# A change to a kernel

A Trainium2 kernel in Tile for eight cores. Each change is traced through the code before it is run; then its result is given, and at the end why.

## The inputs

From the reference program:

~~~python
D_MODEL = 1024
BATCH = 1
SEQ = 512
DEPTH = 2
HEAD_DIM = 64
ROPE_THETA = 10000.0
NORM_EPS = 1e-6
NEG = -1e30
BRANCH_W = D_MODEL // 2
N_BRANCH = 4
NSA_HEADS = BRANCH_W // HEAD_DIM
NSA_KV = 2
NSA_R = NSA_HEADS // NSA_KV
CMP_LEN = 32
CMP_STRIDE = 16
CMP_HIDDEN = 256
SEL_LEN = 64
SEL_TOPK = 16
NSA_WINDOW = 512
SEL_Q_CHUNK = 32
FORCE_BONUS = 1e3
SWA_HEADS = BRANCH_W // HEAD_DIM
SWA_KV = 2
SWA_R = SWA_HEADS // SWA_KV
SWA_WINDOW = 128
Q_BLOCK = 128
CONV_CH = BRANCH_W
CONV_WIDTH = 31
POOL_CH = BRANCH_W
POOL_WINDOWS = (2, 4, 8, 16)
POOL_GROUPS = 4
POOL_GROUP_CH = POOL_CH // POOL_GROUPS
D_FF = ((8 * D_MODEL // 3) + 127) // 128 * 128
FFN_CONV_WIDTH = 3
IN_SIZES = (
    NSA_HEADS * HEAD_DIM,
    3 * 2 * NSA_KV * HEAD_DIM,
    3 * NSA_HEADS,
    SWA_HEADS * HEAD_DIM,
    2 * SWA_KV * HEAD_DIM,
    2 * CONV_CH,
    POOL_CH,
)
IN_COLS = sum(IN_SIZES)
kernel_name = "hybrid_nsa_conformer_pool_swa_block"
_drawn_inputs = setup_float32
def setup_float32(seed: int = 0) -> dict:
    key = jax.random.key(0)
    ks = jax.random.split(key, 24)
    f32 = jnp.float32
    L = DEPTH
    def nrm(k, shape, scale):
        return jax.random.normal(k, shape, f32) * scale
    return {
        "x": nrm(ks[0], (BATCH, SEQ, D_MODEL), 1.0),
        "norm_mix_pre": 1.0 + nrm(ks[1], (L, D_MODEL), 0.05),
        "norm_mix_post": 1.0 + nrm(ks[2], (L, D_MODEL), 0.05),
        "norm_ffn_pre": 1.0 + nrm(ks[3], (L, D_MODEL), 0.05),
        "norm_ffn_post": 1.0 + nrm(ks[4], (L, D_MODEL), 0.05),
        "w_in": nrm(ks[5], (L, D_MODEL, IN_COLS), D_MODEL ** -0.5),
        "nsa_cmp_pos": nrm(ks[6], (L, 2, CMP_LEN, HEAD_DIM), 0.1),
        "nsa_cmp_w1": nrm(ks[7], (L, 2, CMP_LEN * HEAD_DIM, CMP_HIDDEN), (CMP_LEN * HEAD_DIM) ** -0.5),
        "nsa_cmp_w2": nrm(ks[8], (L, 2, CMP_HIDDEN, HEAD_DIM), CMP_HIDDEN ** -0.5),
        "swa_sinks": nrm(ks[9], (L, SWA_HEADS), 0.5),
        "conv_w": nrm(ks[10], (L, CONV_WIDTH, CONV_CH), CONV_WIDTH ** -0.5),
        "conv_b": nrm(ks[11], (L, CONV_CH), 0.01),
        "conv_ln_g": 1.0 + nrm(ks[12], (L, CONV_CH), 0.05),
        "conv_ln_b": nrm(ks[13], (L, CONV_CH), 0.01),
        "pool_w": nrm(ks[14], (L, POOL_GROUPS, POOL_GROUP_CH, POOL_GROUP_CH), POOL_GROUP_CH ** -0.5),
        "pool_scale": 1.0 + nrm(ks[15], (L, POOL_CH), 0.1),
        "w_branch": nrm(ks[16], (L, N_BRANCH, BRANCH_W, D_MODEL), BRANCH_W ** -0.5),
        "w_gate": nrm(ks[17], (L, D_MODEL, N_BRANCH * D_MODEL), D_MODEL ** -0.5),
        "w_o": nrm(ks[18], (L, D_MODEL, D_MODEL), D_MODEL ** -0.5),
        "ffn_w_up": nrm(ks[19], (L, D_MODEL, 2 * D_FF), D_MODEL ** -0.5),
        "ffn_conv_w": nrm(ks[20], (L, FFN_CONV_WIDTH, 2 * D_FF), FFN_CONV_WIDTH ** -0.5),
        "ffn_conv_b": nrm(ks[21], (L, 2 * D_FF), 0.01),
        "ffn_w_down": nrm(ks[22], (L, D_FF, D_MODEL), D_FF ** -0.5),
    }
def setup_float32(seed=0):
    import zlib
    import numpy as np
    out = dict(_drawn_inputs(seed))
    spreads = {}
    factors = {'swa_sinks': 7.055, 'conv_b': 4.637, 'conv_ln_b': 8.0, 'ffn_conv_b': 4.932}
    for name, (base, spread) in spreads.items():
        noise = np.random.default_rng([zlib.crc32(name.encode()), seed]).standard_normal(out[name].shape)
        drawn = base * np.exp(spread * noise) if base else spread * noise
        out[name] = jnp.asarray(drawn.astype(out[name].dtype))
    for name, factor in factors.items():
        out[name] = (out[name] * factor).astype(out[name].dtype)
    return out
def setup_inputs():
    return {k: jnp.asarray(v).astype(jnp.bfloat16) for k, v in setup_float32(0).items()}
~~~

## The kernel

This version passes the check below. Parts that the changes do not touch are left out, as marked.

~~~python
from contextlib import ExitStack
import numpy as np
import ml_dtypes
from concourse import mybir
import concourse.bass as bass
BF = mybir.dt.bfloat16
F32 = mybir.dt.float32
I32 = mybir.dt.int32
AF = mybir.ActivationFunctionType
ALU = mybir.AluOpType
AX = mybir.AxisListType
G8 = [list(range(8))]
# ... lines 13 to 31 left out
def _tables():
# ... lines 33 to 37 left out
    C = np.concatenate([C64, C64], 0)
    S = np.concatenate([S64, S64], 0)
    rope = np.stack([C * 0.125, C, S * 0.125, S], 1)
    ident = np.eye(128)
# ... lines 42 to 72 left out
    for h in range(8):
        gsel[h, :, [h, 8 + h, 16 + h]] = 0.5
# ... lines 75 to 81 stand in the diff
        self.tags = {}
        self.last = 0.0
    def op(self, eng, outs, ins, cost, lat=100.0):
        t = self.clk[eng]
        for a in ins:
            t = max(t, self.ready.get(a.name, 0.0))
        for a in outs:
# ... lines 89 to 100 stand in the diff
class PlannedEngine:
    def __init__(self, eng, key, plan):
        self._eng, self._key, self._plan = eng, key, plan
    def __getattr__(self, name):
# ... lines 105 to 107 left out
        key, plan = self._key, self._plan
        def call(*args, **kw):
            outs = [kw[k] for k in ("out", "accum_out") if kw.get(k) is not None]
            rest = [a for a in args if isinstance(a, bass.AP)]
            if "out" not in kw and rest:
                outs.append(rest.pop(0))
            ins = rest + [v for k, v in kw.items() if isinstance(v, bass.AP) and k not in ("out", "accum_out")]
            n = outs[0].free_size()
            if name == "tensor_reduce" or name == "reduce_sum" or name == "reduce_max":
                n = ins[0].free_size()
            if name == "dma_start":
# ... lines 119 to 125 stand in the diff
                psum = any(a.space == bass.MemoryType.PSUM for a in outs[:1] + ins)
                wide = psum or any(a.dtype == F32 and a.free_size() > 4 for a in outs[:1] + ins)
# ... lines 128 to 133 left out
                plan.op(key, outs, ins, c if key == "DVE" else 2 * c)
            return fn(*args, **kw)
        return call
class Planned:
    def __init__(self, nc, plan):
        self._nc = nc
        self.vector = PlannedEngine(nc.vector, "DVE", plan)
        self.scalar = PlannedEngine(nc.scalar, "ACT", plan)
        self.gpsimd = PlannedEngine(nc.gpsimd, "POOL", plan)
        self.sync = PlannedEngine(nc.sync, "DMA", plan)
    def __getattr__(self, name):
        return getattr(self._nc, name)
def kernel(tc, ins, outs):
    real_nc = tc.nc
    plan = Plan()
# ... lines 149 to 160 left out
    with es:
        cst = es.enter_context(tc.sbuf_pool(name="cst", bufs=1))
        wp = es.enter_context(tc.sbuf_pool(name="wp", bufs=1))
        ap = es.enter_context(tc.sbuf_pool(name="ap", bufs=1))
        hp = es.enter_context(tc.sbuf_pool(name="hp", bufs=2))
        tp = es.enter_context(tc.sbuf_pool(name="tp", bufs=2))
        pp = es.enter_context(tc.psum_pool(name="pp", bufs=1))
        def ps_mm(shape=(128, 256), dt=F32):
            t = pp.tile(list(shape), dt, name="mm", tag="mm", bufs=7)
# ... lines 170 to 182 left out
        W = {}
        held = {}
        def wtile(shape, dt, name, tag=None):
            tag = tag or name
            t = wp.tile(shape, dt, name=name, tag=tag)
            plan.reuse(t, held.get(tag))
            held[tag] = t
            return t
        xf = wtile([128, 4, 1024], BF, name="xf", tag="wu")
        nc.sync.dma_start(out=xf[:, 0:2], in_=ins["x"][0, 0:256, :].rearrange("(i p) d -> p i d", p=128))
        xr = wtile([32, 2, 1024], BF, name="xr", tag="wd")
        ca = cst.tile([128, 256], BF, name="ca")
        nc.sync.dma_start(out=ca[:], in_=ca_d[:, :])
        ident = ca[:, 0:128]
        ones = ca[:, 128:256]
# ... lines 198 to 203 stand in the diff
            g64 = (sp_pid // 4) * 64
# ... lines 205 to 257 stand in the diff
        perm = cb[:, 0:128]
        mdiag = cb[:, 128:256]
        mprev = cb[:, 256:384]
        iddup = cb[:, 384:448]
        prow = cst.tile([16, 2, 128], BF, name="prow")
        nc.gpsimd.dma_start(out=prow[:], in_=ins["nsa_cmp_pos"].rearrange("l o (i a) d -> i (l o) (a d)", a=2))
        nc.gpsimd.dma_start(out=crow[0:31, :, 1], in_=ins["conv_w"].rearrange("l r c -> r l c"))
        nc.gpsimd.dma_start(out=crow[0:30, :, 0], in_=ins["conv_w"][:, 1:31].rearrange("l r c -> r l c"))
        for j, nm in enumerate(("conv_b", "conv_ln_g", "conv_ln_b", "pool_scale")):
            nc.gpsimd.dma_start(out=crow[31 + j:32 + j], in_=ins[nm][:, :].unsqueeze(0).unsqueeze(2).to_broadcast([1, 2, 2, 64]))
        nc.gpsimd.dma_start(out=cb[:], in_=cb_d[:, :])
        rope = cst.tile([128, 4, 512], BF, name="rope")
        nc.gpsimd.dma_start(out=rope[:], in_=rope_d[:, :, :])
        idf = cst.tile([128, 128], F32, name="idf")
        nc.gpsimd.dma_start(out=idf[:], in_=idf_d[:, :])
        cmask = cst.tile([128, 2, 4, 32], F32, name="cmask")
        nc.gpsimd.dma_start(out=cmask[:], in_=cm_d[:, :].rearrange("p (a i n) -> p a i n", a=2, i=4))
        band = cst.tile([128, 3, 128], BF, name="band")
# ... lines 276 to 293 left out
        def newton(v, n, name):
# ... lines 295 to 297 left out
            for _ in range(2):
# ... lines 299 to 303 left out
        def mm(out, lhsT, rhs, start, stop, share=1, **kw):
            n = rhs.free_size() * (4 if rhs.dtype == F32 else 1)
            plan.op("PE", [out], [lhsT, rhs], max(27.0, n / 1.95 / share), 150.0)
            _i = nc.tensor.matmul(out, lhsT=lhsT, rhs=rhs, start=start, stop=stop, **kw)
            SEGL.append((_i.ins.name, plan.clk["PE"]))
        def tr(out, in_, idn):
            n = in_.shape[0] * (4 if in_.dtype == F32 else 1)
            plan.op("PE", [out], [in_, idn], max(27.0, n / 1.95), 150.0)
            _i = nc.tensor.transpose(out, in_, idn)
            SEGL.append((_i.ins.name, plan.clk["PE"]))
        def sig(name):
            EV[name] = plan.last
# ... lines 316 to 323 stand in the diff
        def run():
            while threads:
                best = None
                now = plan.clk["PE"]
# ... lines 328 to 336 left out
                t = best[1]
# ... lines 338 to 344 stand in the diff
                _fr = t[3].gi_frame
                _c0 = plan.clk["PE"]
# ... lines 347 to 349 left out
                _lab = _f.__name__ + str([_f.gi_frame.f_locals.get(x) for x in ("l", "h")])+str(_f.gi_frame.f_lineno)
                try:
                    y = next(t[3])
# ... lines 353 to 355 left out
                print("\nSEG", _lab.replace(" ", ""), round(_c0), round(plan.clk["PE"] - _c0), SEGL[0][0] if SEGL else "-", SEGL[-1][0] if SEGL else "-", round(plan.last), str(y).replace(" ", ""), {k: round(v) for k, v in plan.clk.items()} , flush=True)
# ... lines 357 to 363 stand in the diff
                c_.remote_dma_broadcast_einops(dst, src, remote_sem=recv, **kw)
                c_.wait_inc(recv, 16, acquire=[dst])
            t = max(plan.ready.get(src.name, 0.0) + 1000.0, plan.clk["DMA"]) + dst.nbytes() / 360.0
            plan.clk["DMA"] = t
            plan.ready[dst.name] = t + 900.0
            plan.last = max(plan.last, t + 900.0)
# ... lines 370 to 377 left out
        def norm_send(kind, l, h, name, ev):
            x = xT[h]
# ... lines 380 to 382 left out
            nc.vector.tensor_tensor(xg[:], x[:], gvec(kind, l), ALU.mult)
            yield DEP
# ... lines 385 to 391 stand in the diff
        def resid(ps, kind, l, h, eps):
# ... lines 393 to 395 left out
            nc.vector.tensor_tensor(mg[:], ps[:], gvec(kind, l), ALU.mult)
            yield DEP
# ... lines 398 to 400 left out
            nc.vector.tensor_tensor(xT[h][:], xT[h][:], mr[:], ALU.add)
            yield DEP
        hall = {}
        xT = [cst.tile([128, 8, 32], F32, name=f"xT{h}") for h in range(2)]
        sqj = wtile([128, 2, 1024], BF, name="sqj", tag="wb")
        xn = wtile([128, 4, 1024], BF, name="xn", tag="wo")
        def norm_all(h):
# ... lines 408 to 411 left out
            rs = newton(ss, 2, "rs")
# ... lines 413 to 419 stand in the diff
                    tr(px[:, k], xn[:, 2 * h + i, k * 128:(k + 1) * 128], ident)
                nc.vector.tensor_tensor(hl[:].rearrange("p k r t -> p k (r t)")[:, :, i * 128:(i + 1) * 128], px[:],
                                        gn[:, :, 0].unsqueeze(2).to_broadcast([128, 8, 128]), ALU.mult)
                yield NOW
            hall["hall", 0, h] = hl
            sig(f"hall0{h}")
        def load_x():
            yield "c00"
            for h in range(2):
                px = ps_mm([128, 8, 32], BF)
                for k in range(8):
# ... lines 431 to 438 stand in the diff
        lnp = cst.tile([128, 2, 2], F32, name="lnp")
        snk = cst.tile([128, 2, 2], F32, name="snk")
        def consts():
            pc2 = ps_sm([128, 2, 16], BF)
            for l in range(2):
                nc.tensor.transpose(pc2[:, l], prow[:, l], ident[0:16, 0:16])
            nc.vector.tensor_copy(ppos[:], pc2[:])
            pc = ps_sm([128, 2, 36], BF)
            for l in range(2):
                nc.tensor.transpose(pc[:, l, 0:35], crow[:, l].rearrange("r a c -> r (a c)"), ident[0:35, 0:35])
# ... lines 449 to 452 left out
            diag1(0)
        blk2 = cst.tile([128, 2], BF, name="blk2")
# ... lines 455 to 476 left out
        def diag1(l):
            cdiag = wtile([128, 16, 64], BF, name="cdiag", tag="cdiag")
            nc.vector.scalar_tensor_tensor(
                cdiag[:], iddup.unsqueeze(1).to_broadcast([128, 16, 64]), 0.5,
                cpar[:, l, 0:32:2].unsqueeze(2).to_broadcast([128, 16, 64]), ALU.mult, ALU.mult)
            W[l, "cdiag"] = cdiag
        def diag2(l):
            fdiag = wtile([128, 6, 3, 128], BF, name="fdiag", tag="fdiag")
            for t in range(6):
                sz = 128 if t < 4 else 96
                for j in range(3):
                    nc.gpsimd.tensor_scalar(fdiag[0:sz, t, j, 0:sz], ident[0:sz, 0:sz], fpar[0:sz, t, l, j:j + 1], None, ALU.mult)
            W[l, "fdiag"] = fdiag
        def flat(t, k):
            return t[:, k].rearrange("p r t -> p (r t)")
        def M(l, h):
# ... lines 493 to 495 left out
            Wt, w1 = W[l, "W"], W[l, "w1"]
# ... lines 497 to 587 left out
        def C(l, h):
# ... lines 589 to 592 left out
            w2, xal, qs = W[l, "w2"], W[l, h, "xal"], W[l, h, "qs"]
            nc.vector.tensor_copy(hsel[:, :, 16 * h:16 * h + 16], xal[:, bass.ds(dv_g * 4, 4), 4:12].bitcast(BF))
            sig(f"hs{l}{h}")
            yield DEP
            pk = ps_mm([128, 2, 64])
            for ht in range(2):
                mm(pk[0:64, 0, 0:32], w2[:, 0, ht], hsel[:, ht], ht == 0, ht == 1)
            for ht in range(2):
                mm(pk[0:32, 1, :], hsel[:, 2 + ht], w2[:, 1, ht], ht == 0, ht == 1)
            nc.vector.tensor_scalar(kcT[0:64, h], pk[0:64, 0, 0:32], 0.5, None, ALU.mult)
            nc.vector.tensor_scalar(vc[0:32, h], pk[0:32, 1, :], 0.5, None, ALU.mult)
            yield DEP
# ... lines 605 to 610 left out
            nc.vector.reduce_max(cmx[:], scm[:], axis=AX.X)
            nc.vector.tensor_tensor(scm[:], scm[:], cmx[:].unsqueeze(2).to_broadcast([128, 2, 32]), ALU.subtract)
# ... lines 613 to 619 stand in the diff
            yield DEP
            ptc = ps_mm([32, 2, 128], BF)
            for i in range(2):
                tr(ptc[:, i], pcb[:, i], ident)
            nc.vector.tensor_copy(pcT[0:32, h], ptc[:])
            W[l, h, "cmp"] = csum
            sig(f"cmp{l}{h}")
        def A(l, h):
# ... lines 628 to 630 left out
            Wt = W[l, "W"]
            hh = hall["hall", l, h]
# ... lines 633 to 635 left out
            for j in range(2):
                for k in range(8):
                    mm(pqk[:, j], Wt[:, k, j * 128:(j + 1) * 128], flat(hh, k), k == 0, k == 7)
                yield NOW
# ... lines 640 to 643 left out
            W[l, h, "qs"] = qs
            sig(f"q{l}{h}")
            def rope_in(src, n, ti):
                t1 = tp.tile([128, n, 256], BF, name=f"t1{n}")
                nc.vector.tensor_tensor(t1[:], src, rope[:, ti:ti + n, ts], ALU.mult)
                t2 = tp.tile([128, n, 256], BF, name=f"t2{n}")
                nc.vector.tensor_tensor(t2[:], src, rope[:, 2 + ti:2 + ti + n, ts], ALU.mult)
                return t1, t2
            def rope_mm(t1, t2, n):
                pr_ = ps_mm([128, n, 256])
                mm(pr_[:], ident, t1[:], True, False)
                mm(pr_[:], perm, t2[:], False, True)
# ... lines 656 to 662 stand in the diff
                for k in range(8):
                    mm(pt[:], flat(hh, k)[:, i2 * 128:(i2 + 1) * 128], Wt[:, k, 512:856], k == 0, k == 7)
                nc.scalar.activation(vtok[:, i], pt[:, 0:320], AF.Copy)
                nc.scalar.activation(gat[:, i2], pt[:, 320:344], AF.Tanh, scale=0.5)
                yield NOW
                if i2 == 0:
                    pr_ = rope_mm(*rk, 1)
                    nc.scalar.activation(kwr[:, ts], pr_[:, 0], AF.Copy)
                    pr_ = rope_mm(*rq, 2)
# ... lines 672 to 678 stand in the diff
            yield DEP
            st = {}
            def scores(i2):
# ... lines 682 to 690 stand in the diff
                    mm(S[:, 0:n], qr[:, qi], kk[:, 0:n], True, False)
                    mm(S[:, i * 128:n], ident, mdiag, False, True)
                    if h:
                        nc.vector.tensor_reduce(nm[:, b:b + 1], S[:, 0:n], axis=AX.X, op=ALU.max, negate=True)
                        nc.scalar.activation(P[:, b, 0:n], S[:, 0:n], AF.Exp, bias=nm[:, b:b + 1], accum_out=sm[:, b:b + 1])
                if h == 0:
                    nc.vector.tensor_reduce(nm[:], S2[:, :, 0:n], axis=AX.X, op=ALU.max, negate=True)
                    for b in range(2):
                        nc.scalar.activation(P[:, b, 0:n], S2[:, b, 0:n], AF.Exp, bias=nm[:, b:b + 1], accum_out=sm[:, b:b + 1])
                nd = 1 if i == 0 else 2
                j0 = i + 1 - nd
                Sd = ps_mm([128, 2, 128])
                mm(Sd[:, 0:nd], qr[:, qi], kdr[:, j0 * 128:n], True, False)
# ... lines 704 to 715 stand in the diff
            def transposes(i2):
                i, nd, j0, sm, P, Pd = st[i2]
                PT = ps_mm([128, 2, 4, 128], BF)
# ... lines 719 to 730 stand in the diff
            def values(i2):
                csum = W[l, h, "cmp"]
                i, nd, j0, sm, P, Pd, PTs, PTds = st[i2]
                o = ps_mm([128, 4, 64])
                for b in range(2):
                    for j in range(i + 1):
                        mm(o[:, b], PTs[:, b, j], vtok[:, j, b * 64:(b + 1) * 64], j == 0, j == i)
                for j in range(nd):
# ... lines 739 to 749 stand in the diff
                os_ = st[i2, "os"]
                py = ps_mm([64, 2, 128])
                for b in range(3):
                    mm(py[:, 0], os_[:, b], ident, b == 0, b == 2)
                mm(py[:, 1], os_[:, 3], ident, True, True)
                nc.scalar.activation(yad[:, :, i2 * 128:(i2 + 1) * 128], py[:], AF.Copy)
            scores(0)
            yield NOW
# ... lines 758 to 763 left out
                if i:
                    mm(oo, vtok[:, i - 1, 192:320], band[:, 2], False, True)
# ... lines 766 to 771 stand in the diff
            W[l, h, "ybc"] = ybc
            sig(f"pool{l}{h}")
            yield DEP
            transposes(0)
            yield DEP
# ... lines 777 to 779 left out
            yield DEP
            values(1)
            outs_t(0)
            yield DEP
            outs_t(1)
            ad = hp.tile([128, 4, 2, 256], BF, name="ball_ad")
            bcast(ad[:].rearrange("p k n f -> p k (n f)"), yad[:].rearrange("p n f -> p (n f)"), h, repeat="R (p k) f -> S (R p) k f", sizes={"k": 4})
            W[l, h, "ad"] = ad
# ... lines 788 to 793 stand in the diff
            for n2 in ((2, 1), (0, 3)):
                pgt = ps_mm([128, 2, 256])
                for j, n in enumerate(n2):
                    for k in range(8):
                        mm(pgt[:, j], wg[:, k, n], flat(hh, k), k == 0, k == 7)
                    yield NOW
                s0 = 0 if n2[0] == 2 else 2
                nc.scalar.activation(thg[:, s0:s0 + 2], pgt[:], AF.Tanh, scale=0.5)
            W[l, h, "thg"] = thg
            sig(f"thg{l}{h}")
# ... lines 804 to 809 stand in the diff
            pr = []
            for g2, (ns, ev) in enumerate((((2, 1), "bc"), ((0, 3), "ad"))):
                yield f"{ev}{l}{h}"
                ball = W[l, h, ev]
                pu = ps_mm([128, 2, 256])
                for j, n in enumerate(ns):
                    sl = (1 - j) if ev == "bc" else j
                    for k in range(4):
                        mm(pu[:, j], wb[:, n, k], ball[:, k, sl], k == 0, k == 3)
# ... lines 819 to 825 left out
            mloc = hp.tile([128, 8, 32], BF, name="mloc")
            bcast(mloc[:], m2[:].rearrange("p (s f) -> p s f", s=8), h, rearrange="R p S f -> S p R f")
            yield DEP
            wo = W[l, "wo"]
            pmix = ps_mm([128, 8, 32])
# ... lines 831 to 841 stand in the diff
            def up(t):
                sz = 128 if t < 2 else 96
                pu = ps_mm([128, 2, 256])
                for gv in range(2):
                    for k in range(8):
                        mm(pu[0:sz, gv], wu[:, k, gv, t * 128:t * 128 + sz], flat(hh, k), k == 0, k == 7)
                    if gv == 0:
                        yield NOW
# ... lines 850 to 854 left out
            def cv(t):
                sz = 128 if t < 2 else 96
                pv = ps_mm([128, 2, 256])
                for gv in range(2):
                    for j in range(3):
                        mm(pv[0:sz, gv], fdiag[0:sz, 2 * t + gv, j, 0:sz], ub[0:sz, 2 * t + gv, t0 + j:t0 + j + 256], j == 0, j == 2)
                bias = fpar[0:sz, 2 * t, l, 3:4]
                gb = tp.tile([128, 256], BF, name="gb")
                nc.scalar.activation(gb[0:sz], pv[0:sz, 0], AF.Identity, bias=bias)
                g2 = tp.tile([128, 256], BF, name="g2")
                nc.scalar.activation(g2[0:sz], pv[0:sz, 0], AF.Square, bias=bias)
                nc.vector.tensor_scalar(g2[0:sz], g2[0:sz], GA * GB, GA, ALU.mult, ALU.add)
                nc.vector.tensor_tensor(g2[0:sz], g2[0:sz], gb[0:sz], ALU.mult)
                gt = tp.tile([128, 256], BF, name="gt")
                nc.scalar.activation(gt[0:sz], g2[0:sz], AF.Tanh)
                fv = tp.tile([128, 256], BF, name="fv")
                nc.vector.scalar_tensor_tensor(fv[0:sz], pv[0:sz, 1], fpar[0:sz, 2 * t + 1, l, 3:4], gb[0:sz], ALU.add, ALU.mult)
                f = tp.tile([128, 256], BF, name=f"f{t}")
                nc.vector.scalar_tensor_tensor(f[0:sz], gt[0:sz], 1.0, fv[0:sz], ALU.add, ALU.mult)
                fs.append(f)
# ... lines 875 to 888 stand in the diff
                pd = ps_mm([128, 2, 256])
                for j in range(2):
                    for t in range(3):
                        sz = 128 if t < 2 else 96
                        mm(pd[:, j], wd[0:sz, t, (2 * m + j) * 128:(2 * m + j + 1) * 128], fs[t][0:sz], t == 0, t == 2)
# ... lines 894 to 898 left out
                if m < 3:
                    yield NOW
            rloc = hp.tile([128, 8, 256], BF, name="rloc", tag="rloc")
            bcast(rloc[:], part[:].rearrange("p s m f -> p s (m f)"), h, rearrange="R p S f -> S p R f")
            sig(f"fd{l}{h}")
            yield DEP
            pdn = ps_mm([128, 8, 32])
            for r_ in range(8):
                mm(pdn[:].rearrange("p m t -> p (m t)"), ident, rloc[:, r_], r_ == 0, r_ == 7)
# ... lines 908 to 910 left out
            else:
                pxo = ps_mm([128, 2, 128])
                for q in range(4):
                    for k in range(2):
                        tr(pxo[q * 32:(q + 1) * 32, k], xT[h][:, 2 * q + k], idf[:])
                xo = tp.tile([128, 256], BF, name="xo")
                nc.vector.tensor_copy(xo[:], pxo[:].rearrange("p k t -> p (k t)"))
                xall = hp.tile([128, 8, 256], BF, name="xall", tag="rloc")
                bcast(xall[:], xo[:], h, repeat="R p f -> S p R f")
                for q in range(4):
                    nc.sync.dma_start(out=outs[0][0, h * 256:(h + 1) * 256].rearrange("(r t) d -> t r d", t=32)[:, :, q * 256:(q + 1) * 256], in_=xall[q * 32:(q + 1) * 32])
        def params():
            yield "c00"
            pf = ps_mm([128, 6, 2, 4], BF)
            for gv in range(2):
                for t in range(3):
                    sz = 128 if t < 2 else 96
                    for l in range(2):
                        tr(pf[0:sz, 2 * t + gv, l], frow[:, l, gv, t * 128:t * 128 + sz], ident[0:4, 0:4])
            for t in range(6):
                sz = 128 if t < 4 else 96
# ... lines 932 to 960 stand in the diff
~~~

## The check

Each version is built for the chip and then run in the instruction-level simulator with its race detector on. The run must end, and the outputs must be finite and agree with the reference within bounds. A version can fail by a data race, a semaphore race, a deadlock, NaN or inf, wrong values, a read of memory that it has not written, or a refusal by the build. The simulator fills memory that was never written with NaN and refuses most reads of bytes that still belong to an earlier tile. Tile gives a tile its slot at its first write; tiles of one tag take their slots in the order in which the code first writes them, while other ready work may be reordered; a deadlock over slots is found when the kernel is built.

## Change 1, to the kernel above

~~~diff
--- before.py
+++ after.py
@@ -75,7 +75,8 @@
     return rope, ca, cb, cm, pool.reshape(512, 384), gsel.reshape(1024, 24)
 class Plan:
     def __init__(self):
-        self.clk = {"PE": 0.0, "ACT": 0.0, "DVE": 0.0, "POOL": 0.0, "DMA": 0.0}
+        self.busy = 0.0
+        self.clk = {"PE": 0.0, "ACT": 0.0, "DVE": 0.0, "POOL": 0.0, "DMA": 0.0, "SP": 0.0}
         self.ready = {}
         self.used = {}
         self.slots = []
@@ -89,12 +90,27 @@
             t = max(t, self.tags.get(a.name, 0.0))
         f = t + cost
         self.clk[eng] = f
+        if eng == "PE":
+            self.busy += cost
         for a in list(ins) + list(outs):
             self.used[a.name] = max(self.used.get(a.name, 0.0), f + lat)
         for a in outs:
             self.ready[a.name] = max(self.ready.get(a.name, 0.0), f + lat)
         if eng != "PE":
             self.last = max(self.last, f + lat)
+    def dma(self, outs, ins, cost):
+        t = self.clk["SP"]
+        for a in ins:
+            t = max(t, self.ready.get(a.name, 0.0))
+        for a in outs:
+            t = max(t, self.tags.get(a.name, 0.0))
+        self.clk["SP"] = t + 100.0
+        f = max(t + 500.0, self.clk["DMA"]) + cost
+        self.clk["DMA"] = f
+        for a in outs:
+            self.ready[a.name] = max(self.ready.get(a.name, 0.0), f + 1400.0)
+        for a in ins:
+            self.used[a.name] = max(self.used.get(a.name, 0.0), f + 1400.0)
     def reuse(self, new, old):
         if old is not None:
             self.tags[new.name] = self.used.get(old.name, 0.0)
@@ -119,7 +135,7 @@
                 bytes_ = outs[0].nbytes()
                 if ins[0].shape[-1] * 2 < 512:
                     bytes_ *= 2
-                plan.op("DMA", outs, ins, bytes_ / 360.0, 1900.0)
+                plan.dma(outs, ins, bytes_ / 360.0)
             elif key == "ACT":
                 plan.op("ACT", outs, ins, 60.0 + 0.83 * n)
             else:
@@ -198,6 +214,14 @@
         nrows = wtile([8, 1024], BF, name="nrows", tag="cdiag")
         for i, nm in enumerate(("norm_mix_pre", "norm_mix_post", "norm_ffn_pre", "norm_ffn_post")):
             nc.sync.dma_start(out=nrows[2 * i:2 * i + 2, :], in_=ins[nm][:, :])
+        LOAD = 2
+        tick = cst.tile([1, 128], BF, name="tick")
+        tock = cst.tile([1, 128], BF, name="tock")
+        ticks = iter(range(128))
+        def gate():
+            i = next(ticks)
+            nc.vector.memset(tick[:, i:i + 1], 0.0)
+            nc.sync.dma_start(out=tock[:, i:i + 1], in_=tick[:, i:i + 1])
         def load_w1(l):
             w_in = ins["w_in"][l].rearrange("(k p) c -> p k c", p=128)
             Wt = wtile([128, 8, 856], BF, name="W")
@@ -205,53 +229,77 @@
             b128 = (sp_pid // 2) * 128 - (sp_pid // 4) * 256
             def ld(dst, n, off):
                 nc.sync.dma_start(out=Wt[:, :, dst:dst + n], in_=w_in[:, :, off if isinstance(off, slice) else bass.ds(off, n)])
+            W[l, "W"] = Wt
             ld(384, 64, b128 + g64 + 512)
             ld(448, 64, sp_pid * 64 + 2584)
+            yield LOAD
             ld(320, 64, sp_pid * 64 + 2072)
             ld(256, 64, g64 + 1024)
+            yield LOAD
             if l == 0:
                 nc.sync.dma_start(out=xf[:, 2:4], in_=ins["x"][0, 256:512, :].rearrange("(i p) d -> p i d", p=128))
             w1 = wtile([128, 16, 128], BF, name="w1")
-            nc.sync.dma_start(out=w1[:], in_=ins["nsa_cmp_w1"][l, 0].rearrange("(i p) h -> p i h", p=128))
+            W[l, "w1"] = w1
+            w1s = ins["nsa_cmp_w1"][l, 0].rearrange("(i p) h -> p i h", p=128)
+            for j in range(2):
+                nc.sync.dma_start(out=w1[:, 8 * j:8 * j + 8], in_=w1s[:, 8 * j:8 * j + 8])
+                yield LOAD
             ld(0, 64, sp_pid * 64)
             ld(64, 64, sp_pid * 64 + 1304)
+            yield LOAD
             ld(128, 64, g64 + 768)
             ld(192, 64, g64 + 1816)
+            yield LOAD
             w2 = wtile([128, 2, 2, 64], BF, name="w2")
+            W[l, "w2"] = w2
             ld(512, 64, g64 + 896)
             ld(576, 64, g64 + 1152)
+            yield LOAD
             ld(640, 64, g64 + 1944)
             ld(704, 128, (sp_pid // 2) * 128 + 3096)
+            yield LOAD
             ld(832, 24, slice(1280, 1304))
             nc.sync.dma_start(out=w2[:].rearrange("p v t d -> p (v t) d"), in_=ins["nsa_cmp_w2"][l].rearrange("v (t p) d -> p (v t) d", p=128))
             if l == 0:
                 for h in range(2):
                     nc.sync.dma_start(out=xr[:, h], in_=ins["x"][0, bass.ds(sp_pid * 32 + h * 256, 32), :])
-            W[l, "W"], W[l, "w1"], W[l, "w2"] = Wt, w1, w2
         def load_w2(l):
             wg = wtile([128, 8, 4, 128], BF, name="wg")
             src = ins["w_gate"][l].rearrange("(k p) (n d) -> p k n d", p=128, n=4)
+            W[l, "wg"] = wg
             for k in range(8):
                 nc.sync.dma_start(out=wg[:, k], in_=src[:, k, :, bass.ds(sp_pid * 128, 128)])
-            W[l, "wg"] = wg
-        def load_w3(l):
+                if k % 2:
+                    yield LOAD
+        def load_w3a(l):
             wb = wtile([128, 4, 4, 128], BF, name="wb")
             nc.sync.dma_start(out=wb[:], in_=ins["w_branch"][l].rearrange("n (q k) d -> q n k d", k=4))
             wo = wtile([128, 8, 1024], BF, name="wo")
             wos = ins["w_o"][l].rearrange("(k p) d -> p k d", p=128)
             for j in range(8):
+                if j % 2 == 0:
+                    yield LOAD
                 nc.sync.dma_start(out=wo[:, j:j + 1], in_=wos[:, j:j + 1])
+            W[l, "wb"], W[l, "wo"] = wb, wo
+        def load_w3b(l):
             wu = wtile([128, 8, 2, 352], BF, name="wu", tag="wu")
             us = ins["ffn_w_up"][l].rearrange("(k p) c -> p k c", p=128)
             for gv in range(2):
                 for k in range(0, 8, 2):
+                    if k:
+                        yield LOAD
                     nc.sync.dma_start(out=wu[:, k:k + 2, gv], in_=us[:, k:k + 2, bass.ds(sp_pid * 352 + gv * 2816, 352)])
+            W[l, "wu"] = wu
+        def load_w3c(l):
             wd = wtile([128, 3, 1024], BF, name="wd", tag="wd")
             for t in range(3):
                 sz = 128 if t < 2 else 96
+                if t == 1:
+                    yield LOAD
                 nc.sync.dma_start(out=wd[0:sz, t], in_=ins["ffn_w_down"][l, t * 128:t * 128 + sz, :])
-            W[l, "wb"], W[l, "wo"], W[l, "wu"], W[l, "wd"] = wb, wo, wu, wd
-        load_w1(0)
+            W[l, "wd"] = wd
+        for _ in load_w1(0):
+            pass
         cb = cst.tile([128, 448], BF, name="cb")
         crow = cst.tile([35, 2, 2, 64], BF, name="crow")
         nc.vector.memset(crow[:], 0.0)
@@ -316,8 +364,6 @@
         threads = []
         SEGL = []
         warm = pp.tile([128, 512], F32, name="warm")
-        wsrc = cst.tile([128, 512], BF, name="wsrc")
-        nc.vector.memset(wsrc[:], 0.5)
         def spawn(prio, gen):
             threads.append([prio, 0.0, None, gen])
         NOW, DEP = 0, 1
@@ -338,7 +384,7 @@
                 gap = best[0][0] - now
                 if gap > 600.0:
                     for _ in range(int((gap - 300.0) * 0.75 / 263.0)):
-                        nc.tensor.matmul(warm[:], lhsT=ident, rhs=wsrc[:], start=True, stop=True)
+                        nc.tensor.matmul(warm[:], lhsT=ident, rhs=rope[:, 0], start=True, stop=True)
                 plan.clk["PE"] = best[0][0]
                 plan.last = 0.0
                 SEGL.clear()
@@ -357,7 +403,7 @@
                 if isinstance(y, str):
                     t[1], t[2] = 0.0, y
                 else:
-                    t[1], t[2] = (plan.last if y == DEP else 0.0), None
+                    t[1], t[2] = (plan.last if y == DEP else plan.clk["DMA"] - 1600.0 if y == LOAD else 0.0), None
         def bcast(dst, src, h, **kw):
             with tc.collective(replica_groups=G8, shared_outs=[dst], sems=1, stream=f"h{h}") as c_:
                 (recv,) = c_.sems
@@ -385,7 +431,7 @@
             rr = rstd_of(sq, EPS)
             hT = tp.tile([128, 8, 32], BF, name="hT")
             nc.vector.tensor_tensor(hT[:], xg[:], rr, ALU.mult)
-            hl = hp.tile([128, 8, 8, 32], BF, name=name)
+            hl = hp.tile([128, 8, 8, 32], BF, name=name, tag="hall", bufs=3)
             bcast(hl[:], hT[:], h, repeat="R p k f -> S p k R f")
             hall[name, l, h] = hl
             sig(ev)
@@ -413,7 +459,7 @@
             for i in range(2):
                 nc.vector.tensor_scalar(xn[:, 2 * h + i], xf[:, 2 * h + i], rs[:, i:i + 1], None, ALU.mult)
             yield DEP
-            hl = hp.tile([128, 8, 8, 32], BF, name="hall")
+            hl = hp.tile([128, 8, 8, 32], BF, name="hall", tag="hall", bufs=3)
             for i in range(2):
                 px = ps_mm([128, 8, 128], BF)
                 for k in range(8):
@@ -431,8 +477,7 @@
                     tr(px[:, k, :], xr[:, h, k * 128:(k + 1) * 128], ident[0:32, 0:32])
                 nc.vector.tensor_copy(xT[h][:], px[:])
                 yield NOW
-            yield "hall01"
-            load_w3(0)
+            sig("xT")
         cpar = cst.tile([128, 2, 35], F32, name="cpar")
         ppos = cst.tile([128, 2, 16], BF, name="ppos")
         fpar = cst.tile([128, 6, 2, 4], F32, name="fpar")
@@ -613,7 +658,7 @@
             pcm = tp.tile([128, 2, 32], F32, name="pcm")
             nc.scalar.activation(pcm[:], scm[:], AF.Exp)
             yield DEP
-            csum = tp.tile([128, 2], F32, name="csum")
+            csum = tp.tile([128, 2], F32, name="csum", bufs=4)
             nc.vector.reduce_sum(csum[:], pcm[:], axis=AX.X)
             pcb = tp.tile([128, 2, 32], BF, name="pcb")
             nc.vector.tensor_tensor(pcb[:], pcm[:], cmask[:, 1, 2 * h:2 * h + 2], ALU.mult)
@@ -656,7 +701,7 @@
                 return pr_
             rk = rope_in(kwt[:, ts].unsqueeze(1), 1, 1)
             rq = rope_in(qk[:], 2, 0)
-            gat = tp.tile([128, 2, 24], F32, name="gat")
+            gat = tp.tile([128, 2, 24], F32, name="gat", bufs=4)
             for i2 in range(2):
                 i = 2 * h + i2
                 pt = ps_mm([128, 344])
@@ -672,7 +717,7 @@
                     nc.scalar.activation(qr[:, ts], pr_[:, 0], AF.Copy)
                     nc.scalar.activation(ksr[0:64, ts], pr_[0:64, 1], AF.Copy)
                     nc.vector.tensor_copy(kdr[64:128, ts], pr_[64:128, 1])
-            ga = tp.tile([128, 2, 3], F32, name="ga")
+            ga = tp.tile([128, 2, 3], F32, name="ga", bufs=4)
             nc.vector.scalar_tensor_tensor(gat[:], gat[:], 1.0, gsel[:].unsqueeze(1).to_broadcast([128, 2, 24]), ALU.add, ALU.mult)
             nc.vector.reduce_sum(ga[:], gat[:].rearrange("p i (b h) -> p i b h", b=3), axis=AX.X)
             sig(f"kv{l}{h}")
@@ -682,9 +727,9 @@
                 i = 2 * h + i2
                 n = (i + 1) * 128
                 qi = slice(i * 128, n)
-                sm = tp.tile([128, 4], F32, name="sums")
-                nm = tp.tile([128, 2], F32, name="nm")
-                P = tp.tile([128, 2, 512], BF, name="P")
+                sm = tp.tile([128, 4], F32, name="sums", bufs=4)
+                nm = tp.tile([128, 2], F32, name="nm", bufs=4)
+                P = tp.tile([128, 2, 256 + 256 * h], BF, name=f"P{h}")
                 S2 = ps_mm([128, 2, 256]) if h == 0 else None
                 for b, kk in enumerate((ksr, kwr)):
                     S = S2[:, b] if h == 0 else ps_mm([128, 512])[:, :]
@@ -704,12 +749,12 @@
                 mm(Sd[:, nd - 1], ident, mdiag, False, nd == 1)
                 if nd == 2:
                     mm(Sd[:, 0], ident, mprev, False, True)
-                nmi = tp.tile([128, 1], F32, name="nmd")
+                nmi = tp.tile([128, 1], F32, name="nmd", bufs=4)
                 nc.vector.tensor_reduce(nmi[:], Sd[:, 0:nd].rearrange("p a b -> p (a b)"), axis=AX.X, op=ALU.max, negate=True)
                 nc.vector.tensor_tensor(nmi[:], nmi[:], snk[:, l, 1:2], ALU.min)
-                Pd = tp.tile([128, 2, 128], BF, name="Pd")
+                Pd = tp.tile([128, 2, 128], BF, name="Pd", bufs=4)
                 nc.scalar.activation(Pd[:, 0:nd], Sd[:, 0:nd], AF.Exp, bias=nmi[:], accum_out=sm[:, 3:4])
-                ex = tp.tile([128, 1], F32, name="ex")
+                ex = tp.tile([128, 1], F32, name="ex", bufs=4)
                 nc.scalar.activation(ex[:], nmi[:], AF.Exp, bias=snk[:, l, 0:1])
                 nc.vector.tensor_tensor(sm[:, 3:4], sm[:, 3:4], ex[:], ALU.add)
                 st[i2] = (i, nd, j0, sm, P, Pd)
@@ -719,12 +764,12 @@
                 for b in range(2):
                     for j in range(i + 1):
                         tr(PT[:, b, j], P[:, b, j * 128:(j + 1) * 128], ident)
-                PTs = tp.tile([128, 2, 4, 128], BF, name="PTs")
+                PTs = tp.tile([128, 2, 2 + 2 * h, 128], BF, name=f"PTs{h}")
                 nc.vector.tensor_copy(PTs[:, :, 0:i + 1], PT[:, :, 0:i + 1])
                 PTd = ps_mm([128, 2, 128], BF)
                 for j in range(nd):
                     tr(PTd[:, j], Pd[:, j], ident)
-                PTds = tp.tile([128, 2, 128], BF, name="PTds")
+                PTds = tp.tile([128, 2, 128], BF, name="PTds", bufs=4)
                 nc.scalar.activation(PTds[:, 0:nd], PTd[:, 0:nd], AF.Copy)
                 st[i2] += (PTs, PTds)
             yad = tp.tile([64, 2, 256], BF, name="yad")
@@ -739,11 +784,11 @@
                     mm(o[:, 3], PTds[:, j], vtok[:, j0 + j, 128:192], j == 0, j == nd - 1)
                 mm(o[:, 2], pcT[:, h, i2], vc[:, h], True, True)
                 nc.vector.tensor_copy(sm[:, 2:3], csum[:, i2:i2 + 1])
-                cf = tp.tile([128, 4], F32, name="coef")
+                cf = tp.tile([128, 4], F32, name="coef", bufs=4)
                 nc.vector.reciprocal(cf[:], sm[:])
                 nc.vector.tensor_tensor(cf[:, 0:2], cf[:, 0:2], ga[:, i2, 1:3], ALU.mult)
                 nc.vector.tensor_tensor(cf[:, 2:3], cf[:, 2:3], ga[:, i2, 0:1], ALU.mult)
-                os_ = tp.tile([128, 4, 64], BF, name="os")
+                os_ = tp.tile([128, 4, 64], BF, name="os", bufs=4)
                 nc.vector.tensor_tensor(os_[:], o[:], cf[:].unsqueeze(2).to_broadcast([128, 4, 64]), ALU.mult)
                 st[i2, "os"] = os_
             def outs_t(i2):
@@ -766,6 +811,7 @@
             pld = tp.tile([128, 256], BF, name="pld")
             nc.scalar.activation(pld[:], pq[:], AF.Copy)
             scores(1)
+            yield NOW
             pmx = ps_mm([64, 256])
             mm(pmx[:], poolw[:, l], pld[:], True, True)
             nc.vector.tensor_scalar(ybc[:, 1], pmx[:], cpar[0:64, l, 34:35], None, ALU.mult)
@@ -788,6 +834,7 @@
             sig(f"ad{l}{h}")
         def G(l, h):
             yield f"c{l}{h}"
+            yield f"g{l}"
             wg = W[l, "wg"]
             hh = hall["hall", l, h]
             thg = hp.tile([128, 4, 256], BF, name="thg")
@@ -804,6 +851,7 @@
         def R(l, h):
             yield f"bc{l}{h}"
             yield f"thg{l}{h}"
+            yield f"o{l}"
             wb = W[l, "wb"]
             thg = W[l, h, "thg"]
             m2 = tp.tile([128, 256], BF, name="m2")
@@ -831,11 +879,13 @@
             for m in range(8):
                 for r_ in range(8):
                     mm(pmix[:, m], wo[:, r_, m * 128:(m + 1) * 128], mloc[:, r_], r_ == 0, r_ == 7)
+            sig(f"s3{l}{h}")
             yield from resid(pmix, 1, l, h, 4 * EPS)
             yield from norm_send(2, l, h, "hall2", f"hall2{l}{h}")
             yield f"hall2{l}{h}"
             if h:
                 yield f"ub{l}0"
+            yield f"u{l}"
             wu, fdiag, hh = W[l, "wu"], W[l, "fdiag"], hall["hall2", l, h]
             t0 = 256 * h
             fs = []
@@ -875,14 +925,18 @@
             yield from up(0)
             yield NOW
             yield from up(1)
-            cv(0)
             yield NOW
             yield from up(2)
             sig(f"ub{l}{h}")
+            yield NOW
+            cv(0)
+            yield NOW
             cv(1)
-            yield DEP
+            yield NOW
             cv(2)
-            yield DEP
+            sig(f"cv{l}{h}")
+            yield DEP
+            yield f"d{l}"
             wd = W[l, "wd"]
             part = tp.tile([128, 8, 8, 32], BF, name="part", bufs=1)
             for m in range(4):
@@ -932,29 +986,65 @@
                 nc.vector.tensor_copy(fpar[0:sz, t], pf[0:sz, t])
             yield DEP
             diag2(0)
-        def layer1():
-            yield "fd00"
-            load_w1(1)
+        def gated(gen):
+            for y in gen:
+                yield y
+                gate()
+        def loads():
+            yield from gated(load_w2(0))
+            sig("g0")
+            yield "xT"
+            yield from gated(load_w3a(0))
+            sig("o0")
+            yield LOAD
+            gate()
+            yield from gated(load_w3b(0))
+            sig("u0")
+            yield LOAD
+            gate()
+            yield from gated(load_w3c(0))
+            sig("d0")
+            yield "ad01"
+            gate()
+            yield from gated(load_w1(1))
+            diag1(1)
+            sig("wA")
+            yield "thg01"
+            yield LOAD
+            gate()
+            yield from gated(load_w2(1))
+            sig("g1")
+            yield "s301"
+            yield LOAD
+            gate()
+            yield from gated(load_w3a(1))
+            sig("o1")
+            yield "cv01"
+            yield LOAD
+            gate()
+            yield from gated(load_w3b(1))
+            diag2(1)
+            sig("u1")
             yield "fd01"
-            load_w2(1)
-            load_w3(1)
-            diag1(1)
-            diag2(1)
-            sig("w1")
-        def late(gen):
-            yield "w1"
+            yield LOAD
+            gate()
+            yield from gated(load_w3c(1))
+            sig("d1")
+        def late(ev, gen):
+            yield ev
             yield from gen
-        load_w2(0)
         ET = mybir.EngineType
-        with tc.manual_schedule(engines={ET.PE, ET.Activation, ET.DVE}):
+        def prio(kind, l, h):
+            return (1 + kind, l, h)
+        with tc.manual_schedule(engines={ET.PE, ET.Activation, ET.DVE, ET.SP}):
             spawn((0, 0), norm_all(0))
             spawn((0, 1), norm_all(1))
             spawn((5, 0), load_x())
             spawn((5, 1), params())
-            spawn((0, 2), layer1())
+            spawn((0, 2), loads())
             for l in range(2):
                 for h in range(2):
                     for kind, fn in enumerate((R, M, C, A, G)):
                         g_ = fn(l, h)
-                        spawn((1 + kind, l, h), late(g_) if l else g_)
+                        spawn(prio(kind, l, h), late("wA", g_) if l and kind in (1, 2, 3) else g_)
             run()
~~~

### Trace

1. Hunks in order.
   - Plan: `busy`, an `SP` clock, and `dma()`; `plan.dma` replaces `plan.op` for DMAs.
   - New `LOAD`, `tick`, `tock` ([1,128] BF) and `gate()`.
   - `load_w1`/`load_w2` become generators; `load_w3` splits into a (wb, wo), b (wu), c (wd).
   - `wsrc` is removed; the `warm` matmul streams `rope[:, 0]`.
   - `run` gives `LOAD` a time.
   - `hall` and `hall2` share tag `hall` with 3 slots.
   - `load_x` loses its `hall01` wait and signals `xT`.
   - csum, gat, ga, sums, nm, nmd, Pd, ex, PTds, coef, os get 4 slots; P and PTs split by h.
   - New yields in A, G, R; the cv calls move after up(2).
   - `loads()` replaces `layer1`; `late` takes an event; SP joins the manual schedule.

2. Planner: do the clocks alter data? `dma()` writes `clk`, `ready` and `used`, all floats, and leaves `last` alone. A signal in a segment without ACT, DVE or POOL work then stores 0.0: `sig("xT")` follows `yield NOW`, and `s3` follows only matmuls. Whether a stored 0.0 counts as signalled depends on lines 328 to 336, left out. `EV[name] = plan.last` does create the key.

3. `gate()`: who writes `tick` before the DMA reads it? `nc.vector.memset(tick[:, i:i + 1], 0.0)`, the line above, for the same column. Both tiles are SBUF BF, a 2-byte start is legal, and DMA of one element is legal. Trip 0 uses column 0, trip 1 column 1. `tock` is never read, so the Trainium skill's warning that transfers below 512 B become read-modify-write costs no value. Does `range(128)` suffice? Gates: w2 4, w3a 4+1, w3b 6+1, w3c 1+1, w1 8+1, then 4+1, 4+1, 6+1, 1+1, giving 46. It suffices.

4. `rope[:, 0]` as moving operand: [128,512] BF, one bank of fp32 output. Its writer is `nc.gpsimd.dma_start(out=rope[:], ...)`, traced before `run()`. That is not an SP transfer, so the SP order cannot hold it up, and `warm` has no printed reader. No printed line uses `wsrc` any more.

5. Index ranges of split tiles. At h=0, i is 0 or 1, n is 128 or 256, and `P0` holds 256 columns; `P[:, b, 0:n]` fits, and transposes read j up to 1. `PTs0` has 2 slots in dim 2 and `PTs[:, :, 0:i + 1]` copies at most 2. At h=1, i=3: n=512 and 4 blocks; both fit. In each case what is read was written: values reads j in 0..i.

6. Space: hall goes from 4 x 4096 to 3 x 4096, minus 4096; wsrc minus 1024; P and PTs plus 2048 each; Pd, PTds, os plus 1024 each; tick and tock 512; small ones under 1 KiB. Net is about plus 3.5 KiB. The total cannot be formed from the printed lines.

7. Three slots for `hall`: can a broadcast target be held by a reader stuck behind it? First writes are hall00, hall01, hall2_00, filling the three. The fourth is either hall2_01 or hall10, and takes hall00. Its readers are M, A and G of (0,0); R(0,0) passed `bc00`, `thg00` and `ad00` before sending hall2_00, so those are traced. The fifth can take hall01. If the fifth is hall10, hall2_01 came fourth and R(0,1) has passed its own three events; if the fifth is hall2_01, the same holds. The sixth, hall11, can take hall2_00, whose up reads ended before R(0,0)'s finish or, at latest, need none of hall11. Then hall2_10 takes the next slot, after R(1,0) consumed its events; hall2_11 likewise. No reader waits behind its own replacement. The cross-core part goes through `tc.collective(... shared_outs=[dst] ...)`, unchanged.

8. SP in program order: does a load wait for a reader that itself waits for a later load?
   - wb/wo(0) after `xT`, no longer after `hall01`. wb replaces sqj and wo replaces xn, touched by `norm_all(1)`. If that half were traced later, SP would only sit waiting: its inputs are `xf[:, 2:4]`, issued in `load_w1(0)`, ahead on SP. PE, ACT and DVE do not wait on wb until `o0`. No cycle.
   - wu(0) replaces xf, same argument; wd(0) replaces xr, read before `sig("xT")`.
   - W(1) after `ad01`: A(0,1) is at its end; C(0,1) was consumed through `csum`.
   - wg(1) after `thg01`, wb/wo(1) after `s301`, wu(1) after `cv01`, wd(1) after `fd01`: each follows the last half-1 reader, and half 0 has priority.

   The gate memsets wait on no load: DVE writes fresh columns of `tick`.

9. Names before use. R takes `wb`, `wo` after `o{l}`, `wu` after `u{l}`, `wd` after `d{l}`; G takes `wg` after `g{l}`. `W[1, "fdiag"]` is set by `diag2(1)` before `sig("u1")`; `W[1, "cdiag"]` before `sig("wA")`, and M, C, A of layer 1 are held by `late("wA", ...)`, kinds 1, 2, 3. R and G of layer 1 start on `bc1h` and `c1h`, so they need no late. `W[l, "W"]` is set before its loads are traced, but `wA` stands between for layer 1, and layer 0 drains the generator.

10. Layer 1 begins earlier: can it overwrite persistent tiles while layer 0 still has reads to trace? `ub`: R(1,0) writes only after `u1`, which follows `cv01`, hence after R(0,1)'s last cv. R(0,1) writes columns after `ub00`; R(0,0)'s delayed cv reads t0+j up to 257. Where half 1's writes begin is in lines 850 to 854, left out; the taps suggest 258. vtok, qr and kwr: A(1,h) follows `wA`, after `ad01`; A(0,0) is forced too, since hall10 needs R(0,0), which waits on `ad00`.

11. `cdiag`: `diag1(1)` now follows `ad01` instead of `fd01`. On in-order DVE it waits for layer 0's readers of the old tile, in M, left out. M(0,1) outranks A(0,1), and A needs C(0,1), which comes from M's `xal`. A conv of M(0,1) still untraced at `ad01`, after eight LOAD steps besides, is improbable, though no printed event orders it.

12. PSUM `mm` slots: do the new yields hold a bank? After scores(1), S, Sd and pq are all read. In R the yield before cv holds none; cv opens and closes `pv`, and up's own inner yield is old. `pgt` and `pqk` stay open across two NOW yields as before. All seven `mm` slots would have to be held for a cycle; segments make about one to three allocations.

13. Weighing: no certain fault found. Possible are a slot deadlock (step 11 or 12) and space. The riskiest new access is the W(1) load into W(0)'s slot under SP order, closed by `yield "ad01"`. A pass is the likely outcome; a deadlock is the leading alternative.

Verdict before the run: it passes the check (chance of passing: 72 in 100).

### Result

The version passed the check.

## Why change 1 passed

A near version deadlocked:

~~~text
concourse.bass_interp.DeadlockException: Deadlock detected!
Tile sums_1021 (needed by I-1028, InstActivation from kernel.py::151) is waiting for a slot of tag 'sums' (without tag= or offset=, a tile's tag is its name) of pool 'tp' (bufs=2); all of that tag's slots are held by sums_786, sums_984.
Tile mm_1079 (needed by I-1080, InstMatmult from kernel.py::355) is waiting for a slot of tag 'mm' (without tag= or offset=, a tile's tag is its name) of pool 'pp' (bufs=7); all of that tag's slots are held by mm_1024, mm_1029, mm_1034, mm_1046, mm_1056, mm_1071, mm_747.
If the tiles on a line above must be live at the same time, raise bufs= for their tag or give some of them another tag.
[cut]
~~~

From that version to this one (the hunks that bear on the fault; 5 others are left out):

~~~diff
--- before.py
+++ after.py
@@ -704,5 +702,5 @@
             rk = rope_in(kwt[:, ts].unsqueeze(1), 1, 1)
             rq = rope_in(qk[:], 2, 0)
-            gat = tp.tile([128, 2, 24], F32, name="gat")
+            gat = tp.tile([128, 2, 24], F32, name="gat", bufs=4)
             for i2 in range(2):
                 i = 2 * h + i2
@@ -720,5 +718,5 @@
                     nc.scalar.activation(ksr[0:64, ts], pr_[0:64, 1], AF.Copy)
                     nc.vector.tensor_copy(kdr[64:128, ts], pr_[64:128, 1])
-            ga = tp.tile([128, 2, 3], F32, name="ga")
+            ga = tp.tile([128, 2, 3], F32, name="ga", bufs=4)
             nc.vector.scalar_tensor_tensor(gat[:], gat[:], 1.0, gsel[:].unsqueeze(1).to_broadcast([128, 2, 24]), ALU.add, ALU.mult)
             nc.vector.reduce_sum(ga[:], gat[:].rearrange("p i (b h) -> p i b h", b=3), axis=AX.X)
@@ -730,7 +728,7 @@
                 n = (i + 1) * 128
                 qi = slice(i * 128, n)
-                sm = tp.tile([128, 4], F32, name="sums")
-                nm = tp.tile([128, 2], F32, name="nm")
-                P = tp.tile([128, 2, 512], BF, name="P")
+                sm = tp.tile([128, 4], F32, name="sums", bufs=4)
+                nm = tp.tile([128, 2], F32, name="nm", bufs=4)
+                P = tp.tile([128, 2, 256 + 256 * h], BF, name=f"P{h}")
                 S2 = ps_mm([128, 2, 256]) if h == 0 else None
                 for b, kk in enumerate((ksr, kwr)):
@@ -752,10 +750,10 @@
                 if nd == 2:
                     mm(Sd[:, 0], ident, mprev, False, True)
-                nmi = tp.tile([128, 1], F32, name="nmd")
+                nmi = tp.tile([128, 1], F32, name="nmd", bufs=4)
                 nc.vector.tensor_reduce(nmi[:], Sd[:, 0:nd].rearrange("p a b -> p (a b)"), axis=AX.X, op=ALU.max, negate=True)
                 nc.vector.tensor_tensor(nmi[:], nmi[:], snk[:, l, 1:2], ALU.min)
-                Pd = tp.tile([128, 2, 128], BF, name="Pd")
+                Pd = tp.tile([128, 2, 128], BF, name="Pd", bufs=4)
                 nc.scalar.activation(Pd[:, 0:nd], Sd[:, 0:nd], AF.Exp, bias=nmi[:], accum_out=sm[:, 3:4])
-                ex = tp.tile([128, 1], F32, name="ex")
+                ex = tp.tile([128, 1], F32, name="ex", bufs=4)
                 nc.scalar.activation(ex[:], nmi[:], AF.Exp, bias=snk[:, l, 0:1])
                 nc.vector.tensor_tensor(sm[:, 3:4], sm[:, 3:4], ex[:], ALU.add)
@@ -767,10 +765,10 @@
                     for j in range(i + 1):
                         tr(PT[:, b, j], P[:, b, j * 128:(j + 1) * 128], ident)
-                PTs = tp.tile([128, 2, 4, 128], BF, name="PTs")
+                PTs = tp.tile([128, 2, 2 + 2 * h, 128], BF, name=f"PTs{h}")
                 nc.vector.tensor_copy(PTs[:, :, 0:i + 1], PT[:, :, 0:i + 1])
                 PTd = ps_mm([128, 2, 128], BF)
                 for j in range(nd):
                     tr(PTd[:, j], Pd[:, j], ident)
-                PTds = tp.tile([128, 2, 128], BF, name="PTds")
+                PTds = tp.tile([128, 2, 128], BF, name="PTds", bufs=4)
                 nc.scalar.activation(PTds[:, 0:nd], PTd[:, 0:nd], AF.Copy)
                 st[i2] += (PTs, PTds)
@@ -787,9 +785,9 @@
                 mm(o[:, 2], pcT[:, h, i2], vc[:, h], True, True)
                 nc.vector.tensor_copy(sm[:, 2:3], csum[:, i2:i2 + 1])
-                cf = tp.tile([128, 4], F32, name="coef")
+                cf = tp.tile([128, 4], F32, name="coef", bufs=4)
                 nc.vector.reciprocal(cf[:], sm[:])
                 nc.vector.tensor_tensor(cf[:, 0:2], cf[:, 0:2], ga[:, i2, 1:3], ALU.mult)
                 nc.vector.tensor_tensor(cf[:, 2:3], cf[:, 2:3], ga[:, i2, 0:1], ALU.mult)
-                os_ = tp.tile([128, 4, 64], BF, name="os")
+                os_ = tp.tile([128, 4, 64], BF, name="os", bufs=4)
                 nc.vector.tensor_tensor(os_[:], o[:], cf[:].unsqueeze(2).to_broadcast([128, 4, 64]), ALU.mult)
                 st[i2, "os"] = os_
@@ -814,4 +812,5 @@
             nc.scalar.activation(pld[:], pq[:], AF.Copy)
             scores(1)
+            yield NOW
             pmx = ps_mm([64, 256])
             mm(pmx[:], poolw[:, l], pld[:], True, True)
@@ -927,10 +926,12 @@
             yield NOW
             yield from up(1)
-            cv(0)
             yield NOW
             yield from up(2)
             sig(f"ub{l}{h}")
+            yield NOW
+            cv(0)
+            yield NOW
             cv(1)
-            yield DEP
+            yield NOW
             cv(2)
             sig(f"cv{l}{h}")
~~~

The easiest break is slot reuse under manual scheduling. This change makes `load_w1(1)` start at `ad01` instead of `fd00` and holds only kinds 1 to 3 back, with `late("wA", g_)`, so the threads interleave anew.

`scores` creates `sm`, which `values` reads only several yields later. Each half makes two, so two overlapping halves can need up to four.

The near version kept two slots. Its message shows this: `sums_1021` waits while `sums_786` and `sums_984` hold both, and `mm_1079` waits with all seven `mm` slots held. Likely an in-order engine stood at the write to `sums_1021`, so the work behind it that would have freed the holders and the `mm` tiles could not run.

Here `sm = tp.tile([128, 4], F32, name="sums", bufs=4)` gives four. Its neighbours `nm`, `nmi`, `Pd`, `ex`, `PTds`, `cf`, `os_`, `gat` and `ga` get four as well (`csum` has four here too, but its line is not among the hunks above), and `P` and `PTs` get a tag per half. The added `yield NOW` after `scores(1)` and around the `cv` calls, and the move of `cv(0)` behind `up(2)`, change the traced order too.

The rule is in the message: tiles live together need enough `bufs=` or another tag. No run separates the slots from the yields.

On a chip. No chip run of this version is shown, and a pass in the simulator leaves that open.

The trace in hindsight. The forecast was right, but no step closed the risk that the near run shows: step 1 lists the four-slot tags, step 5 checks only the ranges of `P` and `PTs`, step 6 only bytes, and nothing counts two overlapping halves against two `sums` slots.

Step 1 is false at "the cv calls move after up(2)": only `cv(0)` moves, as `cv(1)` and `cv(2)` already stood there. Step 3 miscounts: the loaders' yields give 38 gates and `loads()` calls `gate()` seven times itself, so there are 45, not 46; `range(128)` still suffices.

Step 7 is unsupported at "then hall2_10 takes the next slot". `resid(pmix, 1, l, h, ...)` precedes `norm_send(2, ...)`, and R(1,0) may send `hall2_10` before `hall11`, since R(0,1) sends `hall11` only at its end; no printed line fixes that order.

Step 12's "about one to three" is a guess; one `scores` call takes two `mm` tiles at h=0 and three at h=1, and if `pq` (its allocation is left out) is taken in the segment of `scores(1)`, that makes four at h=1.

Steps 2, 10 and 11 rest on left-out lines, and so does step 8 at W(1), since it does not name M, which reads `W` and `w1` in lines that are not printed. The pass settles the slot and space doubts for this build.

To carry over. When a change lets two instances of a manually ordered thread overlap, count for each tag the tiles alive from first write to last read or write across both, and compare that with `bufs`.
